# A change to a kernel

A Trainium2 kernel in raw Bass. Each change is traced through the code before it is run; then its result is given, and at the end why.

## The inputs

From the reference program:

~~~python
D_MODEL = 1024
BATCH = 1
SEQ = 1024
DEPTH = 2
DEC_BATCH = 1
DEC_SEQ = 256
PAST_LEN = 128
N_EVEN = (DEPTH + 1) // 2
N_ODD = DEPTH // 2
RW_HEADS = 8
RW_HEAD_DIM = 64
RW_WIDTH = RW_HEADS * RW_HEAD_DIM
RW_DECAY_RANK = 64
RW_ICLR_RANK = 64
RW_GATE_RANK = 128
RW_COLS = 3 * RW_WIDTH + 2 * RW_DECAY_RANK + 2 * RW_ICLR_RANK + RW_GATE_RANK
RW_GN_EPS = 64e-5
GD_HEADS = 4
GD_HEAD_DIM = 128
GD_WIDTH = GD_HEADS * GD_HEAD_DIM
GD_CONV = 5
GD_CHUNK = 64
GD_NORM_EPS = 1e-6
GD_COLS = 4 * GD_WIDTH + 4 * GD_HEADS
AB_COLS = RW_COLS + GD_COLS
AB_OUT = RW_WIDTH + GD_WIDTH
AT_Q_HEADS = 16
AT_KV_HEADS = 4
AT_GROUP = AT_Q_HEADS // AT_KV_HEADS
AT_HEAD_DIM = 64
AT_WINDOW = 128
AT_BLOCK = 128
AT_COLS = (AT_Q_HEADS + 2 * AT_KV_HEADS) * AT_HEAD_DIM
ROPE_DIM = AT_HEAD_DIM // 4
ROPE_THETA = 500000.0
N_EXPERTS = 32
N_GROUPS = 8
EXPERTS_PER_GROUP = N_EXPERTS // N_GROUPS
GROUP_SCORE_TOP = 2
TOP_K = 2
MOE_FF = 256
MOE_BLOCK = 128
ALPHA = (2 * DEPTH) ** 0.25
~~~

The reference program's inputs, by name, type and shape:

~~~text
x_prompt: float32 [1, 1024, 1024]
x_sample: float32 [1, 256, 1024]
c_prompt: float32 [1, 1024]
c_sample: float32 [1, 1024]
ada_w: float32 [2, 2, 1024, 3072]
ada_b: float32 [2, 2, 3072]
ln_g: float32 [2, 2, 1024]
ln_b: float32 [2, 2, 1024]
ab_w_in: float32 [1, 1024, 3984]
rw_mu: float32 [1, 1920]
rw_w0: float32 [1, 2, 512]
rw_w_up: float32 [1, 2, 64, 512]
rw_a0: float32 [1, 2, 512]
rw_a_up: float32 [1, 2, 64, 512]
rw_g_up: float32 [1, 128, 512]
rw_k_k: float32 [1, 512]
rw_k_a: float32 [1, 512]
rw_r_k: float32 [1, 8, 64]
rw_gn_g: float32 [1, 512]
rw_gn_b: float32 [1, 512]
gd_conv: float32 [1, 5, 1536]
gd_A_log: float32 [1, 2, 4]
gd_dt_bias: float32 [1, 2, 4]
gd_norm_g: float32 [1, 128]
ab_w_out: float32 [1, 1024, 1024]
at_w_in: float32 [1, 1024, 1536]
at_sink: float32 [1, 16]
at_w_out: float32 [1, 1024, 1024]
router_w: float32 [1024, 32]
router_bias: float32 [32]
moe_w_gate: float32 [2, 32, 1024, 256]
moe_w_up: float32 [2, 32, 1024, 256]
moe_w_down: float32 [2, 32, 256, 1024]
~~~

## The kernel

This version passes the check below. Parts that the changes do not touch are left out, as marked.

~~~python
import math
from contextlib import ExitStack
import concourse.bass as bass
import numpy as np
from concourse import mybir
F32 = mybir.dt.float32
I32 = mybir.dt.int32
U32 = mybir.dt.uint32
ALU = mybir.AluOpType
ACT = mybir.ActivationFunctionType
AX = mybir.AxisListType
ds = bass.ds
P = 128
# ... lines 14 to 17 left out
TILES = T // P
TP = S_PROMPT // P
SEQ_TILES = ((0, TP), (TP, TILES))
# ... lines 21 to 24 left out
RW_W = RW_H * RW_N
GD_H, GD_N = 4, 128
GD_W = GD_H * GD_N
RW_GN_EPS = 64e-5
GD_NORM_EPS = 1e-6
AT_H, AT_KV, AT_N = 16, 4, 64
# ... lines 31 to 33 left out
E, GROUPS, PER = 32, 8, 4
FF = 256
OVER = 20
MAX_OVER = T // P
BLOCKS = E + OVER
CONST = {}
# ... lines 40 to 44 left out
    CONST[_name] = slice(_at, _at + _w)
    _at += _w
CONST_W = _at
DECAY = math.exp(-0.5)
NEG = -1e30
# ... lines 50 to 130 left out
def ada_modulation(nc, a):
# ... lines 132 to 136 left out
    with Phase(nc, "ada") as ph:
# ... lines 138 to 140 left out
        pick = ph.sb("pick", [P, 2, 2])
# ... lines 142 to 146 left out
        bank = ph.banks(8)
# ... lines 148 to 246 left out
def input_projection(nc, a):
# ... lines 248 to 250 left out
    with Phase(nc, "inp") as ph:
# ... lines 252 to 267 left out
        bank = ph.banks(8)
# ... lines 269 to 282 left out
        with nc.Block() as block:
# ... lines 284 to 431 left out
            def _(dve):
# ... lines 433 to 440 left out
                for q, (first, last) in enumerate(SEQ_TILES):
                    with dve.Fori(first // 2, last // 2) as p:
                        for j in range(2):
                            dve.wait_ge(xt, 2 * p + (j + 3))
                            at = dve.snap((2 * p + j) * P)
                            for k in range(KC):
                                ins = nc.vector.tensor_scalar(hT[:, k, ds(at, P)],
# ... lines 448 to 538 left out
def per_head(col, n):
    return col.unsqueeze(2).broadcast_to([P, col.shape[1], n])
# ... lines 541 to 543 left out
class BlockSolve:
# ... lines 545 to 547 left out
        self.S = ph.sb("S_diag", [P, 8, 32])
        self.N = ph.sb("N_lane", [P, 8 * self.PAD])
        self.Dinv = ph.sb("Dinv", [P, 8, 16])
        self.X = [ph.sb(f"X_lane{d}", [P, 8, 32]) for d in range(2)]
        self.W = ph.sb("W_lane", [P, 8, 32])
# ... lines 553 to 561 left out
        (r0, c0), (r1, c1), (r2, c2) = ((2, 1), (1, 0), (2, 0)) if d == 0 else ((0, 1), (1, 2), (0, 2))
# ... lines 563 to 581 left out
    def rows(self, dve, link, d, n):
        block, c0, s0 = (n, 0, 0) if d == 0 else (7 - n, 8 - n, 32 - 4 * n)
        X, W, at = self.X[d], self.W, 32 * c0 + 4 * block
# ... lines 585 to 594 left out
def rwkv_mixer(nc, a):
    zt, zf, y_out, bonus_out = a["zt"], a["zf"], a["rw_y"], a["rw_bonus"]
    C0, C1 = CONST["ident"].start, CONST["mask_k1"].stop
    NT = 2 * TILES
    with Phase(nc, "rwkv") as ph:
        cf = ph.sb("consts", [P, C1 - C0])
# ... lines 601 to 627 left out
        X = ph.sb("X", [P, 2, 8, P])
# ... lines 629 to 636 left out
        bank = ph.banks(8)
# ... lines 638 to 641 left out
        cst, rk_l, n_sum, n_root, rr_r, raw, th_r, cum, half, dec_r, ec_r, ops, kdir_r, ik_r, b_sum, zeroed, zero_st, scaled = (
# ... lines 643 to 653 left out
        def row_of(i):
            t = i // 2
            lo, hi = SEQ_TILES[t >= TP]
# ... lines 657 to 663 left out
        with nc.Block() as block:
# ... lines 665 to 710 left out
            def _(pe):
# ... lines 712 to 742 left out
                def products(i, kind, pairs):
# ... lines 744 to 750 left out
                    for q in pairs:
                        for e in range(2):
                            if kind == 1 and q == 2:
                                pe.wait_ge(prod_ev, 8 * i + (3 if e else 1))
                            part = slice(64 * e, 64 * e + 64)
# ... lines 756 to 770 left out
                def level5_apply(i):
                    hi, lo = lower(i % 2)[0:2]
# ... lines 773 to 784 left out
                def level6(i):
                    hi, lo = lower(i % 2)[2:4]
# ... lines 787 to 791 left out
                def level6_apply(i):
                    hi, lo = lower(i % 2)[2:4]
# ... lines 794 to 798 left out
                def from_state(i, part):
# ... lines 800 to 808 left out
                    for q in range(4):
                        pe.matmul(b[:, q * P:(q + 1) * P], arT[:, i % 3, q, part, :], Hp[:, d, q, :], start=q == 0, stop=False,
                                  skip_group_check=True)
# ... lines 812 to 824 left out
                def out_and_state(i):
                    pe.wait_ge(u_ev, i + 1)
                    for q in range(4):
                        for e in range(2):
                            c = (2 * q + e) * 64
                            mm = pe.matmul(bank[0][:, c:c + 64], BP[:, i % 3, e, q, 1, :], Un[:, c:c + 64], start=False, stop=True,
                                           skip_group_check=True)
# ... lines 832 to 867 left out
            def _(act):
# ... lines 869 to 879 left out
                def place(i):
# ... lines 881 to 908 left out
                def level5_apply(i):
                    d = i % 2
                    hi, lo = (1, 0) if d == 0 else (2, 3)
# ... lines 912 to 921 left out
                def level6(i):
                    hi = lower(i % 2)[2]
# ... lines 924 to 927 left out
                def level6_apply(i):
                    hi, lo = lower(i % 2)[2:4]
# ... lines 930 to 939 left out
                def decays(i):
# ... lines 941 to 950 left out
                    act.activation(ec[:, i % 5], bank[3][:, 0:4], ACT.Exp, bias=bias[:, 6:7]).then_inc(ec_r, 1)
                for s in range(-4, NT):
# ... lines 953 to 959 left out
                    if have(s):
                        act.wait_ge(u_mm, s + 1)
                        act.activation(Un[:], bank[1][:], ACT.Copy, scale=-1.0).then_inc(u_ev, 1)
# ... lines 963 to 984 left out
            def _(pool):
                pool.memset(X[:], 0.0).then_inc(cleared, 1)
# ... lines 987 to 1003 left out
                def clear(i):
                    hi, lo = (1, 0) if i % 2 == 0 else (2, 3)
                    pool.wait_ge(y6_mm, i + 1)
                    pool.wait_ge(n_root, min(i + 4, NT))
                    pool.memset(X[quad(hi), i % 2, :, quad(lo)], 0.0).then_inc(x_clear, 1)
# ... lines 1009 to 1018 left out
            def _(dve):
# ... lines 1020 to 1026 left out
                def state_scaled(i):
# ... lines 1028 to 1033 left out
                    dve.tensor_tensor(Hp[:, d], H[:, d], per_head(ec[:, i % 5], P), ALU.mult).then_inc(hp, 1)
# ... lines 1035 to 1041 left out
                def masked(i, kind):
# ... lines 1043 to 1048 left out
                    for q in (0, 2):
                        for e in range(2):
                            dst = (BP[:, i % 3, e, q:q + 2] if kind == 0 else KP[:, i % 2, e, q:q + 2])
                            dve.wait_ge(prod, 8 * i + (4 * kind + q + e + 1))
                            dve.tensor_tensor(dst.rearrange("p q a t -> p q (a t)"), heads(product_bank(kind, e, q)[:], 256),
                                              const(mask).unsqueeze(1).broadcast_to([P, 2, 256]), ALU.mult).then_inc(prod_ev, 1)
                def state(i):
# ... lines 1056 to 1062 left out
                    dve.tensor_tensor(H[:, d], H[:, d], per_head(ec[:, i % 5], P), ALU.mult).then_inc(h_done, 1)
# ... lines 1064 to 1085 left out
                def bonus_sum(i):
# ... lines 1087 to 1090 left out
                    dve.tensor_reduce(bonus[:, i % 2], heads(rr[:], 64), AX.X, ALU.add).then_inc(b_sum, 1)
                def block_solve(i, d):
# ... lines 1093 to 1107 left out
                    dve.transpose(solve.O[:].rearrange("p c h r -> p (c h r)"),
                                  solve.X[d][:].rearrange("p c t -> p (c t)")).then_inc(solved, 1)
# ... lines 1110 to 1131 left out
def deltanet_mixer(nc, a):
# ... lines 1133 to 1135 left out
    NT, C = TILES, 8 * TILES
    with Phase(nc, "delta") as ph:
        cf = ph.sb("consts", [P, CONST_W])
# ... lines 1139 to 1154 left out
        W = ph.sb("W", [P, 2, GD_W])
# ... lines 1156 to 1161 left out
        S = ph.sb("S", [P, 8, P])
        X = ph.sb("X", [P, 2, 8, P])
# ... lines 1164 to 1166 left out
        bank = ph.banks(8)
# ... lines 1168 to 1186 left out
        def mirror(i):
            first, last = SEQ_TILES[i >= TP]
# ... lines 1189 to 1191 left out
        with nc.Block() as block:
            @block.sync
            def _(sp):
# ... lines 1195 to 1197 left out
                sp.dma_start(cf[:], a["const_f"]).then_inc(cst, 16)
# ... lines 1199 to 1224 left out
            def _(pe):
# ... lines 1226 to 1234 left out
                def g_rows(i):
# ... lines 1236 to 1239 left out
                    for d in range(2):
                        for h in range(4):
                            pe.matmul(bank[6 + d][:, h * P:(h + 1) * P], gb[:, 4 * d + h, :], const("incl"), start=True, stop=False,
                                      skip_group_check=True)
                            mm = pe.matmul(bank[6 + d][:, h * P:(h + 1) * P], ident, const("floor"), start=False, stop=True,
                                           skip_group_check=True)
                        mm.then_inc(grow, 1)
                def turned(i, which):
                    j = i % 2
                    for n in which:
                        part, d = n // 2, n % 2
# ... lines 1251 to 1369 left out
            def _(act):
                by_d = lambda t: t.rearrange("p (i d h) -> p d i h", d=2, h=4)
                act.wait_ge(ab_l, 16 * 3)
                act.activation(neg_a[:], neg_a[:], ACT.Exp).then_inc(e_r, 1)
                act.wait_ge(x_r, 1)
                act.activation(t8[:, 1], t8[:, 1], ACT.Exp, scale=-1.0).then_inc(e_r, 1)
                act.activation(t8[:, 2], t8[:, 2], ACT.Exp, scale=-1.0).then_inc(e_r, 1)
# ... lines 1377 to 1381 left out
                act.activation(eg[:, 0:2], gc[:], ACT.Exp).then_inc(eg_r, 1)
                act.wait_ge(small, 1)
                act.activation(eg[:, 2], eg[:, 2], ACT.Exp).then_inc(eg_r, 1)
# ... lines 1385 to 1387 left out
                def spread(i):
                    if i > 0:
                        act.wait_ge(grow, 2 * i)
                    act.activation(gb[:], g[:, 8 * i:8 * i + 8].unsqueeze(2).broadcast_to([P, 8, P]), ACT.Copy).then_inc(gb_r, 1)
# ... lines 1392 to 1399 left out
                def turned(i, which):
                    for n in which:
                        part, d = n // 2, n % 2
# ... lines 1403 to 1406 left out
                        act.activation(kqT[:, i % 4, 4 * d:4 * d + 4, part, :], heads(bank[b][:], P), ACT.Copy).then_inc(tr_ev, 1)
                def place(i):
# ... lines 1409 to 1419 left out
                def stack(i):
# ... lines 1421 to 1423 left out
                    for b in range(4):
                        act.activation(solve.S[quad(b)], BP[quad(b), i % 3, :, 0, quad(b)], ACT.Copy, scale=-1.0).then_inc(stacked, 1)
                def level5(i):
                    if i > 0:
                        act.wait_ge(x64_mm, 3 * i)
                    for e in range(2):
                        act.wait_ge(y5_mm, 2 * i + e + 1)
                        for n in range(2):
                            r, c = 2 * n + 1, 2 * n
                            act.activation(Y5[quad(r), 4 * e:4 * e + 4, quad(c)], heads(bank[4 + e][quad(r), :], P)[:, :, quad(c)],
                                           ACT.Copy, scale=-1.0).then_inc(y5_ev, 1)
# ... lines 1435 to 1445 left out
                def level6(i):
# ... lines 1447 to 1449 left out
                    act.activation(Y6[64:128], heads(bank[6][64:128, :], 64), ACT.Copy, scale=-1.0).then_inc(y6_ev, 1)
# ... lines 1451 to 1453 left out
                def solved_copy(i):
# ... lines 1455 to 1457 left out
                    for d in range(2):
                        act.wait_ge(w_mm, 2 * i + d + 1)
                        for h in range(4):
                            act.activation(W2[:, d, h * P:(h + 1) * P], bank[d][:, h * P:(h + 1) * P], ACT.Copy,
                                           scale=col(keep, i, 4 * d + h)).then_inc(w2_ev, 1)
                        act.activation(W[:, d], bank[d][:], ACT.Copy).then_inc(w_ev, 1)
# ... lines 1464 to 1488 left out
            def _(pool):
                pool.memset(X[:], 0.0).then_inc(cleared, 1)
# ... lines 1491 to 1493 left out
                def clear(i):
# ... lines 1495 to 1499 left out
                    pool.memset(X[quad(1), i % 2, :, quad(0)], 0.0).then_inc(x_clear, 1)
                rows512 = zt.rearrange("t (c n) -> (t c) n", n=GD_W)
                def gather(dst, part, i, sem):
                    pool.indirect_dma_start(out=dst, out_offset=None, in_=rows512,
                                            in_offset=bass.IndirectOffsetOnAxis(ap=back[:, part, i:i + 1], axis=0)).then_inc(sem, 16)
# ... lines 1505 to 1534 left out
            def _(dve):
# ... lines 1536 to 1553 left out
                dve.sem_inc(ln_r, 1)
                dve.wait_ge(ln_r, 2)
                link(dve.scalar_tensor_tensor(t8[:, 0], t8[:, 0], 0.0, t8[:, 1], ALU.max, ALU.add))
                dve.tensor_tensor(g[:].rearrange("p (i c) -> p i c", c=8), t8[:, 0].rearrange("p (i c) -> p i c", c=8),
                                  neg_a[:].unsqueeze(1).broadcast_to([P, TILES, 8]), ALU.mult).then_inc(g_r, 1)
# ... lines 1559 to 1566 left out
                dve.sem_inc(s_r, 2)
                def right_side(i):
# ... lines 1569 to 1573 left out
                    for d in range(2):
                        dve.wait_ge(ks_mm, 2 * i + d + 1)
                        for h in range(4):
                            ins = dve.scalar_tensor_tensor(rhs[:, d, h * P:(h + 1) * P], bank[d][:, h * P:(h + 1) * P],
                                                           col(neg, i, 4 * d + h), kv[:, j, d, GD_W + h * P:GD_W + (h + 1) * P],
                                                           ALU.mult, ALU.add)
                        ins.then_inc(rhs_r, 1)
                    for d in range(2):
                        dve.wait_ge(qs_mm, 2 * i + d + 1)
                        dve.tensor_tensor(heads(qs[:, d], P), heads(bank[2 + d][:], P),
                                          per_head(eg[:, 0, 8 * i + 4 * d:8 * i + 4 * d + 4], P), ALU.mult).then_inc(qs_r, 1)
                def masked(i):
# ... lines 1586 to 1589 left out
                    for n, b in enumerate((4, 5, 7, 6)):
                        dve.wait_ge(prod, 4 * i + n + 1)
                        dve.tensor_tensor(BP[:, i % 3, 2 * n:2 * n + 2], bank[b][:].rearrange("p (h a t) -> p h a t", h=2, a=2),
                                          DD[:, 2 * n:2 * n + 2].unsqueeze(2).broadcast_to([P, 2, 2, P]), ALU.mult).then_inc(prod_ev, 1)
                def state(i):
                    if i == TP - 1:
                        dve.wait_ge(s_mm, 2 * i + 2)
                        link(dve.memset(S[:], 0.0))
                        dve.sem_inc(s_r, 2)
                    else:
                        for d in range(2):
                            dve.wait_ge(s_mm, 2 * i + d + 1)
                            dve.wait_ge(qs_mm, 2 * i + 2)
                            for h in range(4):
                                ins = dve.scalar_tensor_tensor(S[:, 4 * d + h], S[:, 4 * d + h], col(eg[:, 1], i, 4 * d + h),
                                                               bank[d][:, h * P:(h + 1) * P], ALU.mult, ALU.add)
                            ins.then_inc(s_r, 1)
# ... lines 1607 to 1615 left out
                def block_solve(i):
# ... lines 1617 to 1628 left out
                    dve.transpose(solve.O[:].rearrange("p c h r -> p (c h r)"),
                                  solve.X[0][:].rearrange("p c t -> p (c t)")).then_inc(solved, 1)
# ... lines 1631 to 1640 left out
                        state(s)
                        out(s)
def mod_row(a, m, q, part):
    return a["mod"][m, q:q + 1, part * D:(part + 1) * D].broadcast_to([P, D])
def close_mixer(nc, a, layer):
    x_in, x_out, h_out = a["x_in" if layer == 0 else "x_mid2"], a["x_mid"], a["h_rows"]
    w_dram = (a["ab_w_out"] if layer == 0 else a["at_w_out"])[0]
# ... lines 1648 to 1653 stand in the diff
        w_out = ph.sb("w_out", [P, KC, D])
        grow = ph.sb("grow", [P, 2, D])
        ln = ph.sb("ln", [P, 2, D])
        lncol = ph.sb("lncol", [P, 2, KC])
        mcol = ph.sb("mcol", [P, 2, 2, KC])
        gcol = ph.sb("gcol", [P, 2, 2, KC])
        x = ph.sb("x", [P, 3, D])
# ... lines 1661 to 1669 left out
        rw = ph.sb("rw", [P, KC, E])
        rb = ph.sb("rb", [P, E])
        sc = ph.sb("sc", [P, 2, W])
        r6 = ph.sb("r6", [P, 6, NT * GROUPS])
        r8 = ph.sb("r8", [P, 3, NT * GROUPS])
        r32 = ph.sb("r32", [P, 2, W])
        r4 = ph.sb("r4", [P, 6, NT * PER])
        r1 = ph.sb("r1", [P, 4, NT])
        one = ph.sb("one", [P, 2, TILES + 1, E])
        gate, dest_i, blk_i, idx = a["gates"], a["dest"], a["blk"], a["idx"]
        gsum = ph.sb("gsum", [P, TILES])
        upto = ph.sb("upto", [P, TILES + 1, E])
        place = ph.sb("place", [P, TILES + 1, E])
        nb = ph.sb("nb", [P, 4, E])
        cmp = ph.sb("cmp", [P, BLOCKS, E])
# ... lines 1685 to 1702 left out
        bank = ph.banks(8)
        cst, ln_l, w_l, router_l, grow_l, cols_r, vec, vec_a, vec_c, own = (ph.sem(n) for n in (
# ... lines 1705 to 1709 left out
        out_mm, taken, x2_r, var_r, root, rec_r, n_r, x1_r, n_tr, h_ev, lg, b_tr, b_ev, sg = (ph.sem(n) for n in (
# ... lines 1711 to 1713 left out
        pos_in, pos_mm, hot_r, idx_mm = (ph.sem(n) for n in ("one_hots_ready", "pos_mm", "places_ready", "idx_mm"))
# ... lines 1715 to 1719 left out
        with nc.Block() as block:
            @block.sync
            def _(sp):
                sp.dma_start(cf[:], a["const_f"][:, 0:CONST["ident"].stop]).then_inc(cst, 16)
# ... lines 1724 to 1759 left out
                sp.dma_start(rw[:], a["router_w"].rearrange("(k p) n -> p k n", p=P)).then_inc(router_l, 16)
                sp.dma_start(rb[:], a["router_bias"].rearrange("(a n) -> a n", a=1).broadcast_to([P, E])).then_inc(router_l, 16)
                sp.dma_start(tok[:], a["const_tok"]).then_inc(router_l, 16)
# ... lines 1763 to 1765 left out
            def _(pe):
# ... lines 1767 to 1800 left out
                def router(i):
                    pe.wait_ge(h_ev, i + 1)
                    for k in range(KC):
                        mm = pe.matmul(bank[6][:, E * i:E * (i + 1)], hT[:, i % 2, k, :], rw[:, k, :], start=k == 0, stop=k == KC - 1)
                    mm.then_inc(lg, 1)
# ... lines 1806 to 1819 left out
                for s in range(0, NT + 2):
# ... lines 1821 to 1824 left out
                    if have(s - 2):
                        if s == 2:
                            pe.wait_ge(router_l, 48)
                        router(s - 2)
                    if have(s):
                        project(s, 1)
                    if have(s + 1):
                        turn_cat(s + 1)
                    if have(s - 1):
                        turn_n(s - 1)
# ... lines 1835 to 1843 stand in the diff
                for n in range(2 * NT):
                    mm = pe.matmul(bank[1][:, 0:BLOCKS], at_pos[:, n, :], in_blk[:, n, :], start=n == 0, stop=n == 2 * NT - 1)
                mm.then_inc(idx_mm, 1)
            @block.scalar
            def _(act):
                act.wait_ge(cst, 16 * (5 if layer == 0 else 1))
                def squares(i):
                    if layer:
# ... lines 1852 to 1864 left out
                def normalise(i):
# ... lines 1866 to 1869 left out
                    for n in range(RW_H):
                        act.activation(yn[:, j, 64 * n:64 * n + 64], yo[:, r, 0, 0, 64 * n:64 * n + 64], ACT.Identity,
                                       scale=hs[:, j, n:n + 1], bias=nm[:, j, 1, n:n + 1]).then_inc(yn_r, 1)
                def copy_cat(i):
                    if i > 1:
                        act.wait_ge(out_mm, 2 * (i - 1))
                    for c in range(2):
                        act.wait_ge(cat_tr, 2 * i + c + 1)
                        act.activation(catT[:, i % 2, 4 * c:4 * c + 4].rearrange("p k t -> p (k t)"), bank[c][:], ACT.Copy,
                                       scale=ng[:, 0:1] if c == 1 and layer == 0 else 1.0).then_inc(cat_ev, 1)
                def norm_rows(i):
# ... lines 1881 to 1886 left out
                    act.activation(n_[:, i % 2], x2[:], ACT.Identity, scale=mv[:, i % 2, 2:3], bias=mv[:, i % 2, 3:4]).then_inc(n_r, 1)
                def shifted(i):
# ... lines 1889 to 1892 left out
                    for k in range(KC):
                        ins = act.activation(hT[:, i % 2, k], bank[4 + k // 4][:, (k % 4) * P:(k % 4 + 1) * P], ACT.Identity,
                                             scale=gcol[:, q, 0, k:k + 1], bias=gcol[:, q, 1, k:k + 1])
                    ins.then_inc(h_ev, 1)
# ... lines 1897 to 1900 left out
                    for c in range(2):
                        act.wait_ge(b_tr, 2 * i + c + 1)
                        act.activation(h[:, j, c * 512:(c + 1) * 512], bank[c][:], ACT.Copy).then_inc(b_ev, 1)
                for i in range(2):
                    squares(i)
                    normalise(i)
                copy_cat(0)
# ... lines 1908 to 1913 stand in the diff
                        rows_back(s - 2)
                    if have(s + 2):
                        normalise(s + 2)
                    if have(s + 1):
                        copy_cat(s + 1)
                    if have(s - 1):
                        if s == 1:
# ... lines 1921 to 1927 stand in the diff
                jlink = Chain(dve, vec_a)
                clink = Chain(dve, vec_c)
                dve.wait_ge(cst, 16 * (5 if layer == 0 else 1))
                rank = cf[:, CONST["rank"]]
                def means(i):
                    if layer:
                        return
# ... lines 1935 to 1941 left out
                    jlink(dve.tensor_reduce(nm[:, j, 1], heads(ys, 64), AX.X, ALU.add))
# ... lines 1943 to 1950 left out
                def scales(i):
# ... lines 1952 to 1955 left out
                    jlink(dve.reciprocal(hs[:, j], hs[:, j]))
                    dve.tensor_tensor(nm[:, j, 1], nm[:, j, 0], hs[:, j, 0:RW_H], ALU.mult).then_inc(hrec, 1)
                def joined(i):
# ... lines 1959 to 1963 left out
                    jlink(dve.tensor_tensor(heads(v[:, r], 64), heads(v[:, r], 64), per_head(bon[:, r, 0], 64), ALU.mult))
# ... lines 1965 to 1971 left out
                    for n in range(GD_H):
                        cols = slice(P * n, P * n + P)
                        ins = dve.scalar_tensor_tensor(cat[:, j, RW_W + P * n:RW_W + P * n + P], yo[:, r, 1, 0, cols],
# ... lines 1975 to 1977 left out
                def residual(i):
# ... lines 1979 to 1981 left out
                    for c in range(2):
                        cols = slice(c * 512, (c + 1) * 512)
# ... lines 1984 to 1993 left out
                def scaled(i):
                    j = i % 2
                    dve.wait_ge(root, i + 1)
                    clink(dve.reciprocal(mv[:, j, 2:3], mv[:, j, 2:3]))
# ... lines 1998 to 2005 left out
                def columns():
                    dve.wait_ge(ln_l, 16 * 8)
                    link(dve.tensor_scalar(mcol[:, :, 0], mcol[:, :, 0], 1.0, None, ALU.add))
                    for q in range(2):
                        link(dve.tensor_tensor(gcol[:, q, 0], lncol[:, 0], mcol[:, q, 0], ALU.mult))
                        link(dve.tensor_tensor(gcol[:, q, 1], lncol[:, 1], mcol[:, q, 0], ALU.mult))
                        link(dve.tensor_tensor(gcol[:, q, 1], gcol[:, q, 1], mcol[:, q, 1], ALU.add))
# ... lines 2013 to 2061 stand in the diff
                joined(0)
                means(1)
                variances(1)
                scales(1)
                for s in range(0, NT + 1):
                    if s == 0:
                        columns()
                    if have(s - 1):
                        residual(s - 1)
                    if have(s + 2):
                        means(s + 2)
                    if have(s - 1):
                        scaled(s - 1)
                    if have(s + 1):
                        joined(s + 1)
                    if have(s + 2):
                        variances(s + 2)
                    if have(s - 1):
# ... lines 2080 to 2096 stand in the diff
                more(dve.tensor_tensor(cmp[:, 0:MAX_OVER].rearrange("p m e -> p e m"), per_head(nb[:, 0], MAX_OVER),
                                       rank[:, 1:1 + MAX_OVER].unsqueeze(1).broadcast_to([P, E, MAX_OVER]), ALU.is_gt))
                more(dve.tensor_reduce(nb[:, 1], cmp[:, 0:MAX_OVER].rearrange("p m e -> p e m"), AX.X, ALU.add))
                more(dve.tensor_tensor_scan(nb[:, 2], cf[:, CONST["ones"]][:, 0:E], nb[:, 1], 0.0, ALU.mult, ALU.add))
                more(dve.tensor_tensor(nb[:, 3], nb[:, 2], nb[:, 1], ALU.subtract))
                more(dve.tensor_tensor(nb[:, 3], nb[:, 3], rank[:, 0:E], ALU.subtract))
                more(dve.tensor_scalar(nb[:, 3], nb[:, 3], float(E - 1), float(P), ALU.add, ALU.mult))
                more(dve.tensor_scalar(upto[:, 0:TILES], place[:, 0:TILES], float(P), None, ALU.is_ge))
                more(dve.tensor_tensor(upto[:, 0:TILES], upto[:, 0:TILES], nb[:, 3].unsqueeze(1).broadcast_to([P, TILES, E]), ALU.mult))
                more(dve.tensor_tensor(place[:, 0:TILES], place[:, 0:TILES], upto[:, 0:TILES], ALU.add))
                more(dve.tensor_scalar(nb[:, 0], rank[:, 0:E], float(P), None, ALU.mult))
                more(dve.tensor_tensor(place[:, 0:TILES], place[:, 0:TILES], nb[:, 0].unsqueeze(1).broadcast_to([P, TILES, E]), ALU.add))
                for c in range(2):
                    more(dve.tensor_tensor(one[:, c, 0:TILES], one[:, c, 0:TILES], place[:, 0:TILES], ALU.mult))
                    more(dve.tensor_reduce(dest[:, c], one[:, c, 0:TILES], AX.X, ALU.add))
                places = dest[:].rearrange("p c t -> p (c t)")
                past = cmp[:].rearrange("p b e -> p (b e)")[:, 0:2 * NT * (BLOCKS + 1)].rearrange("p (n b) -> p n b", b=BLOCKS + 1)
                more(dve.tensor_tensor(past, places.unsqueeze(2).broadcast_to([P, 2 * NT, BLOCKS + 1]),
                                       cf[:, CONST["steps"]].unsqueeze(1).broadcast_to([P, 2 * NT, BLOCKS + 1]), ALU.is_ge))
                more(dve.tensor_tensor(in_blk[:], past[:, :, 0:BLOCKS], past[:, :, 1:BLOCKS + 1], ALU.subtract))
                more(dve.tensor_reduce(lane[:, 0], past[:, :, 1:BLOCKS + 1], AX.X, ALU.add))
                more(dve.scalar_tensor_tensor(lane[:, 1], lane[:, 0], -float(P), places, ALU.mult, ALU.add))
                more(dve.tensor_tensor(at_pos[:], lane[:, 1].unsqueeze(2).broadcast_to([P, 2 * NT, P]),
                                       cf[:, CONST["lane"]].unsqueeze(1).broadcast_to([P, 2 * NT, P]), ALU.is_equal))
                for c in range(2):
                    more(dve.tensor_tensor(in_blk[:, NT * c:NT * c + NT], in_blk[:, NT * c:NT * c + NT], per_head(tok[:], BLOCKS), ALU.mult))
                dve.sem_inc(hot_r, 1)
                more(dve.tensor_copy(dest_i[:], dest[:]))
                more(dve.tensor_tensor(cmp[:, 0:OVER], nb[:, 2].unsqueeze(1).broadcast_to([P, OVER, E]), per_head(rank[:, 0:OVER], E), ALU.is_le))
                more(dve.tensor_reduce(blk[:, 0, 0:OVER], cmp[:, 0:OVER], AX.X, ALU.add))
                more(dve.tensor_scalar(blk[:, 1, 0:OVER], blk[:, 0, 0:OVER], float(E - 1), None, ALU.min))
                more(dve.tensor_copy(blk[:, 1, OVER:OVER + 1], nb[:, 2, E - 1:E]))
                more(dve.tensor_copy(blk_i[:, 0:OVER + 1], blk[:, 1, 0:OVER + 1]))
                dve.wait_ge(idx_mm, 1)
                more(dve.tensor_scalar(past[:, 0, 0:BLOCKS], bank[1][:, 0:BLOCKS], 0.25, None, ALU.add))
                more(dve.tensor_copy(idx[:], past[:, 0, 0:BLOCKS]))
# ... lines 2133 to 2146 left out
def experts(nc, a, layer):
    wg, wu, wd = (a[n][layer] for n in ("moe_w_gate", "moe_w_up", "moe_w_down"))
    with Phase(nc, f"moe{layer}") as ph:
# ... lines 2150 to 2156 left out
        sg = ph.sb("sg", [P, 2, FF])
# ... lines 2158 to 2160 left out
        bank = ph.banks(8)
# ... lines 2162 to 2170 left out
        def both_sections(eng, body):
            body(0, E)
            more = eng.value_load(blk[0:1, OVER:OVER + 1], min_val=0, max_val=OVER)
# ... lines 2174 to 2177 left out
        with nc.Block() as block:
            @block.sync
            def _(sp):
                sp.dma_start(ident[:], a["const_f"][:, CONST["ident"]]).then_inc(cst, 16)
                def body(first, count):
                    with sp.Fori(first // 2, (first + count) // 2) as p:
                        for j in range(2):
# ... lines 2185 to 2187 left out
                            sp.dma_start(wgu[:, j, :, 0, :], wg[ds(e, 1)].rearrange("a (k p) n -> p (a k) n", p=P)).then_inc(w_l[j], 16)
# ... lines 2189 to 2191 left out
            def _(pool):
                def body(first, count):
                    with pool.Fori(first // 2, (first + count) // 2) as p:
                        for j in range(2):
# ... lines 2196 to 2198 left out
                            pool.sem_inc(own, 1)
# ... lines 2200 to 2203 left out
            def _(pe):
                pe.wait_ge(cst, 16)
                pe.sem_inc(x_tr, 2)
                pe.sem_inc(y_mm, 4)
                pe.sem_inc(gu_mm, 2)
# ... lines 2209 to 2258 left out
            def _(act):
                act.sem_inc(xt_ev, 2)
                act.sem_inc(ht_ev, 1)
                act.sem_inc(y_ev[0], 1)
                act.sem_inc(y_st[0], 16)
                act.sem_inc(y_st[1], 16)
# ... lines 2265 to 2269 left out
                def silu(b, j):
                    act.wait_ge(gu_mm, b + 3)
                    act.activation(sg[:, j], bank[2 + j][:, 0:FF], ACT.Silu).then_inc(sg_r, 1)
# ... lines 2273 to 2290 left out
                def body(first, count):
# ... lines 2292 to 2313 left out
                    for j in range(2):
                        act.wait_ge(y_st[j], 16 * ((first + count) // 2 + 1))
                both_sections(act, body)
            @block.vector
            def _(dve):
                dve.sem_inc(y_ev[1], 1)
                def hidden(b, j):
                    dve.wait_ge(sg_r, b + 1)
                    dve.tensor_tensor(hid[:, j], sg[:, j], bank[2 + j][:, FF:2 * FF], ALU.mult).then_inc(hid_r, 1)
# ... lines 2323 to 2339 left out
def combine(nc, a):
    NT = TILES
    with Phase(nc, "comb") as ph:
# ... lines 2343 to 2355 left out
        with nc.Block() as block:
# ... lines 2357 to 2389 left out
            def _(act):
                def weigh(i):
                    r = i % 3
                    act.wait_ge(y_l[r], 32 * (i // 3) + 32)
                    act.activation(y[:, r, 0], y[:, r, 0], ACT.Copy, scale=gates[:, 0, i:i + 1]).then_inc(weighed, 1)
                def norm_rows(i):
# ... lines 2396 to 2399 left out
                    act.activation(t[:, r], t[:, r], ACT.Identity, scale=mv[:, r, 2:3], bias=mv[:, r, 3:4]).then_inc(n_r, 1)
# ... lines 2401 to 2454 left out
def combine_project(nc, a):
    NT = TILES
    with Phase(nc, "cq") as ph:
# ... lines 2458 to 2476 left out
        bank = ph.banks(8)
# ... lines 2478 to 2490 left out
        with nc.Block() as block:
            @block.sync
            def _(sp):
# ... lines 2494 to 2506 left out
                sp.dma_start(ident[:], a["const_f"][:, CONST["ident"]]).then_inc(cols_l, 16)
# ... lines 2508 to 2584 left out
            def _(act):
                def weigh(i):
                    act.wait_ge(y_l[i % 2], 32 * (i // 2) + 32)
                    act.activation(y[:, i % 2, 0], y[:, i % 2, 0], ACT.Copy, scale=gates[:, 0, i:i + 1]).then_inc(weighed, 1)
                def norm_rows(i):
# ... lines 2590 to 2593 left out
                    act.activation(t[:, j], t[:, j], ACT.Identity, scale=mv[:, j, 2:3], bias=mv[:, j, 3:4]).then_inc(n_r, 1)
# ... lines 2595 to 2605 left out
                def store(i):
                    j = i % 2
                    for c in range(3):
                        act.wait_ge(tr, 3 * i + c + 1)
                        dst = (qT[:, j, 0:4], qT[:, j, 4:8], kT[:, j])[c]
                        act.activation(dst.rearrange("p k t -> p (k t)"), bank[5 + c][:], ACT.Copy,
                                       scale=AT_N ** -0.5 if c < 2 else 1.0).then_inc(tr_ev, 1)
# ... lines 2613 to 2636 left out
            def _(dve):
# ... lines 2638 to 2675 left out
                def scale_shift(i):
# ... lines 2677 to 2680 left out
                    for k in range(KC):
                        ins = dve.tensor_scalar(hT[:, j, k], bank[k // 4][:, (k % 4) * P:(k % 4 + 1) * P],
                                                scol[:, q, 1, k:k + 1], scol[:, q, 0, k:k + 1], ALU.mult, ALU.add)
                    ins.then_inc(h_ev, 1)
# ... lines 2685 to 2718 left out
def window_attention(nc, a):
    W3 = 3 * P
    with Phase(nc, "attn") as ph:
# ... lines 2722 to 2734 left out
        bank = ph.banks(8)
# ... lines 2736 to 2742 left out
        with nc.Block() as block:
            @block.sync
            def _(sp):
# ... lines 2746 to 2748 left out
                for j in range(2):
# ... lines 2750 to 2753 left out
                    if j == 0:
                        sp.dma_start(ident[:], a["const_f"][:, CONST["ident"]]).then_inc(cst, 16)
# ... lines 2756 to 2774 left out
            def _(pe):
                pe.wait_ge(cst, 32)
                pe.wait_ge(cleared, 2)
                pe.sem_inc(o_mm, 2)
                pe.sem_inc(t_mm, 4)
# ... lines 2780 to 2923 left out
~~~

## The check

Each version is built for the chip and then run in the instruction-level simulator with its race detector on. The run must end, and the outputs must be finite and agree with the reference within bounds. A version can fail by a data race, a semaphore race, a deadlock, NaN or inf, wrong values, a read of memory that it has not written, or a refusal by the build. The simulator fills memory that was never written with NaN and refuses most reads of bytes that still belong to an earlier tile.

## Change 1, to the kernel above

~~~diff
--- before.py
+++ after.py
@@ -1648,6 +1648,7 @@
     m = 2 * layer
     NT, W = TILES, TILES * E
     HN = RW_H + GD_H
+    EARLY = NT - 1
     with Phase(nc, f"close{layer}") as ph:
         cf = ph.sb("consts", [P, CONST["ident"].stop])
         tok = ph.sb("tok", [P, TILES])
@@ -1835,9 +1836,7 @@
                 pe.wait_ge(pos_in, 1)
                 pe.wait_ge(b_ev, 2 * NT)
                 pe.matmul(bank[0][:, 0:TILES * E], cf[:, CONST["before"]],
-                          one[:, 0, 0:TILES].rearrange("p t e -> p (t e)"), start=True, stop=False, skip_group_check=True)
-                pe.matmul(bank[0][:, 0:TILES * E], cf[:, CONST["before"]],
-                          one[:, 1, 0:TILES].rearrange("p t e -> p (t e)"), start=False, stop=False, skip_group_check=True)
+                          place[:, 0:TILES].rearrange("p t e -> p (t e)"), start=True, stop=False, skip_group_check=True)
                 pe.matmul(bank[0][:, 0:(TILES + 1) * E], cf[:, CONST["ones"]], upto[:].rearrange("p t e -> p (t e)"),
                           start=False, stop=True, skip_group_check=True).then_inc(pos_mm, 1)
                 pe.wait_ge(hot_r, 1)
@@ -1908,6 +1907,9 @@
                 for s in range(0, NT + 2):
                     if have(s - 1):
                         norm_rows(s - 1)
+                    if s == NT:
+                        act.wait_ge(lg, EARLY)
+                        act.activation(sc[:, 0, 0:EARLY * E], bank[6][:, 0:EARLY * E], ACT.Exp, scale=-1.0).then_inc(sg, 1)
                     if have(s + 2):
                         squares(s + 2)
                     if have(s - 2):
@@ -1921,7 +1923,7 @@
                             act.wait_ge(cols_r, 1)
                         shifted(s - 1)
                 act.wait_ge(lg, NT)
-                act.activation(sc[:, 0], bank[6][:, 0:W], ACT.Exp, scale=-1.0).then_inc(sg, 1)
+                act.activation(sc[:, 0, EARLY * E:W], bank[6][:, EARLY * E:W], ACT.Exp, scale=-1.0).then_inc(sg, 1)
             @block.vector
             def _(dve):
                 link = Chain(dve, vec)
@@ -2013,49 +2015,57 @@
                     dve.sem_inc(cols_r, 1)
                     dve.wait_ge(grow_l, 32)
                     link(dve.tensor_scalar(grow[:], grow[:], 1.0, None, ALU.add))
-                def route():
-                    dve.wait_ge(router_l, 48)
-                    dve.wait_ge(sg, 1)
+                def route(part, lo, hi):
+                    dve.wait_ge(sg, part + 1)
+                    nt = hi - lo
                     by_tile = lambda t, n: t.rearrange("p (t n) -> p t n", n=n)
-                    across = lambda c, n: c.unsqueeze(2).broadcast_to([P, NT, n])
-                    link(dve.tensor_scalar(sc[:, 0], sc[:, 0], 1.0, None, ALU.add))
-                    link(dve.reciprocal(sc[:, 0], sc[:, 0]))
-                    link(dve.tensor_tensor(by_tile(sc[:, 1], E), by_tile(sc[:, 0], E), rb[:].unsqueeze(1).broadcast_to([P, NT, E]), ALU.add))
-                    g4 = sc[:, 1].rearrange("p (g e) -> p g e", e=PER)
+                    across = lambda c, n: c.unsqueeze(2).broadcast_to([P, nt, n])
+                    we, wg, wp = slice(lo * E, hi * E), slice(lo * GROUPS, hi * GROUPS), slice(lo * PER, hi * PER)
+                    s0, s1 = sc[:, 0, we], sc[:, 1, we]
+                    best, first, pick = r8[:, 0, wg], r8[:, 1, wg], r8[:, 2, wg]
+                    raw, biased, hot = r4[:, 0, wp], r4[:, 1, wp], r4[:, 4, wp]
+                    m0, m1, m2, m3 = (r1[:, n, lo:hi] for n in range(4))
+                    link(dve.tensor_scalar(s0, s0, 1.0, None, ALU.add))
+                    link(dve.reciprocal(s0, s0))
+                    link(dve.tensor_tensor(by_tile(s1, E), by_tile(s0, E), rb[:].unsqueeze(1).broadcast_to([P, nt, E]), ALU.add))
+                    g4 = s1.rearrange("p (g e) -> p g e", e=PER)
                     pairs = [(e1, e2) for e1 in range(PER) for e2 in range(e1 + 1, PER)]
                     for n, (e1, e2) in enumerate(pairs):
-                        ins = dve.tensor_tensor(r6[:, n], g4[:, :, e1], g4[:, :, e2], ALU.add)
+                        ins = dve.tensor_tensor(r6[:, n, wg], g4[:, :, e1], g4[:, :, e2], ALU.add)
                     link(ins)
-                    link(dve.tensor_reduce(r8[:, 0], r6[:].rearrange("p a g -> p g a"), AX.X, ALU.max))
-                    link(dve.tensor_reduce(r1[:, 0], by_tile(r8[:, 0], GROUPS), AX.X, ALU.max))
-                    link(dve.tensor_tensor(by_tile(r8[:, 1], GROUPS), by_tile(r8[:, 0], GROUPS), across(r1[:, 0], GROUPS), ALU.is_equal))
-                    link(dve.scalar_tensor_tensor(by_tile(r8[:, 1], GROUPS), rank[:, 0:GROUPS].unsqueeze(1).broadcast_to([P, NT, GROUPS]), -64.0,
-                                                  by_tile(r8[:, 1], GROUPS), ALU.add, ALU.mult))
-                    link(dve.tensor_reduce(r1[:, 1], by_tile(r8[:, 1], GROUPS), AX.X, ALU.min))
-                    link(dve.tensor_tensor(by_tile(r8[:, 2], GROUPS), by_tile(r8[:, 1], GROUPS), across(r1[:, 1], GROUPS), ALU.is_equal))
-                    pick = per_head(r8[:, 2], PER)
-                    for n in range(2):
-                        ins = dve.tensor_tensor(r32[:, n].rearrange("p (g e) -> p g e", e=PER),
-                                                sc[:, n].rearrange("p (g e) -> p g e", e=PER), pick, ALU.mult)
+                    link(dve.tensor_reduce(best, r6[:, :, wg].rearrange("p a g -> p g a"), AX.X, ALU.max))
+                    link(dve.tensor_reduce(m0, by_tile(best, GROUPS), AX.X, ALU.max))
+                    link(dve.tensor_tensor(by_tile(first, GROUPS), by_tile(best, GROUPS), across(m0, GROUPS), ALU.is_equal))
+                    link(dve.scalar_tensor_tensor(by_tile(first, GROUPS), rank[:, 0:GROUPS].unsqueeze(1).broadcast_to([P, nt, GROUPS]), -64.0,
+                                                  by_tile(first, GROUPS), ALU.add, ALU.mult))
+                    link(dve.tensor_reduce(m1, by_tile(first, GROUPS), AX.X, ALU.min))
+                    link(dve.tensor_tensor(by_tile(pick, GROUPS), by_tile(first, GROUPS), across(m1, GROUPS), ALU.is_equal))
+                    for n, s in enumerate((s0, s1)):
+                        ins = dve.tensor_tensor(r32[:, n, we].rearrange("p (g e) -> p g e", e=PER),
+                                                s.rearrange("p (g e) -> p g e", e=PER), per_head(pick, PER), ALU.mult)
                     link(ins)
-                    for n in range(2):
-                        ins = dve.tensor_reduce(by_tile(r4[:, n], PER), r32[:, n].rearrange("p (t g e) -> p t e g", g=GROUPS, e=PER),
+                    for n, t in enumerate((raw, biased)):
+                        ins = dve.tensor_reduce(by_tile(t, PER), r32[:, n, we].rearrange("p (t g e) -> p t e g", g=GROUPS, e=PER),
                                                 AX.X, ALU.add)
                     link(ins)
                     for c in range(2):
-                        link(dve.tensor_reduce(r1[:, 2], by_tile(r4[:, 1], PER), AX.X, ALU.max))
-                        link(dve.tensor_tensor(by_tile(r4[:, 4], PER), by_tile(r4[:, 1], PER), across(r1[:, 2], PER), ALU.is_equal))
-                        link(dve.scalar_tensor_tensor(by_tile(r4[:, 4], PER), rank[:, 0:PER].unsqueeze(1).broadcast_to([P, NT, PER]), -64.0,
-                                                      by_tile(r4[:, 4], PER), ALU.add, ALU.mult))
-                        link(dve.tensor_reduce(r1[:, 3], by_tile(r4[:, 4], PER), AX.X, ALU.min))
-                        link(dve.tensor_tensor(by_tile(r4[:, 2 + c], PER), by_tile(r4[:, 4], PER), across(r1[:, 3], PER), ALU.is_equal))
+                        chosen, weight = r4[:, 2 + c, wp], r4[:, 5, wp]
+                        link(dve.tensor_reduce(m2, by_tile(biased, PER), AX.X, ALU.max))
+                        link(dve.tensor_tensor(by_tile(hot, PER), by_tile(biased, PER), across(m2, PER), ALU.is_equal))
+                        link(dve.scalar_tensor_tensor(by_tile(hot, PER), rank[:, 0:PER].unsqueeze(1).broadcast_to([P, nt, PER]), -64.0,
+                                                      by_tile(hot, PER), ALU.add, ALU.mult))
+                        link(dve.tensor_reduce(m3, by_tile(hot, PER), AX.X, ALU.min))
+                        link(dve.tensor_tensor(by_tile(chosen, PER), by_tile(hot, PER), across(m3, PER), ALU.is_equal))
                         if c == 0:
-                            link(dve.scalar_tensor_tensor(r4[:, 1], r4[:, 2], NEG, r4[:, 1], ALU.mult, ALU.add))
-                        link(dve.tensor_tensor(r4[:, 5], r4[:, 2 + c], r4[:, 0], ALU.mult))
-                        link(dve.tensor_reduce(gate[:, c], by_tile(r4[:, 5], PER), AX.X, ALU.add))
-                        link(dve.tensor_tensor(one[:, c, 0:NT].rearrange("p t (g e) -> p t g e", e=PER),
-                                               by_tile(r8[:, 2], GROUPS).unsqueeze(3).broadcast_to([P, NT, GROUPS, PER]),
-                                               by_tile(r4[:, 2 + c], PER).unsqueeze(2).broadcast_to([P, NT, GROUPS, PER]), ALU.mult))
+                            link(dve.scalar_tensor_tensor(biased, chosen, NEG, biased, ALU.mult, ALU.add))
+                        link(dve.tensor_tensor(weight, chosen, raw, ALU.mult))
+                        link(dve.tensor_reduce(gate[:, c, lo:hi], by_tile(weight, PER), AX.X, ALU.add))
+                        link(dve.tensor_tensor(one[:, c, lo:hi].rearrange("p t (g e) -> p t g e", e=PER),
+                                               by_tile(pick, GROUPS).unsqueeze(3).broadcast_to([P, nt, GROUPS, PER]),
+                                               by_tile(chosen, PER).unsqueeze(2).broadcast_to([P, nt, GROUPS, PER]), ALU.mult))
+                    link(dve.tensor_tensor(place[:, lo:hi], one[:, 0, lo:hi], one[:, 1, lo:hi], ALU.add))
+                    for t in range(lo, hi):
+                        link(dve.tensor_tensor(upto[:, t + 1], upto[:, t], place[:, t], ALU.add))
                 means(0)
                 variances(0)
                 scales(0)
@@ -2080,17 +2090,16 @@
                         kept(s - 1)
                     if have(s + 2):
                         scales(s + 2)
-                route()
+                dve.wait_ge(router_l, 48)
+                link(dve.memset(upto[:, 0], 0.0))
+                route(0, 0, EARLY)
+                route(1, EARLY, NT)
+                dve.sem_inc(pos_in, 1)
                 more = link
                 more(dve.tensor_tensor(gsum[:], gate[:, 0], gate[:, 1], ALU.add))
                 more(dve.reciprocal(gsum[:], gsum[:]))
                 for c in range(2):
                     more(dve.tensor_tensor(gate[:, c], gate[:, c], gsum[:], ALU.mult))
-                more(dve.memset(upto[:, 0], 0.0))
-                more(dve.tensor_tensor(place[:, 0:TILES], one[:, 0, 0:TILES], one[:, 1, 0:TILES], ALU.add))
-                for t in range(TILES):
-                    more(dve.tensor_tensor(upto[:, t + 1], upto[:, t], place[:, t], ALU.add))
-                dve.sem_inc(pos_in, 1)
                 dve.wait_ge(pos_mm, 1)
                 more(dve.tensor_copy(place[:].rearrange("p t e -> p (t e)"), bank[0][:, 0:(TILES + 1) * E]))
                 more(dve.tensor_scalar(nb[:, 0], place[:, TILES], 1.0 / P, None, ALU.mult))
~~~

### Trace

1. Hunks in order.
- `EARLY = NT - 1` is added, and with it the split at tile NT-1.
- PE: the two `before` matmuls over `one[:, 0]` and `one[:, 1]` become one over `place[:, 0:TILES]`. Bank 0 and semaphores `pos_in`, `b_ev`, `pos_mm` are involved.
- ACT: at `s == NT`, a new `wait_ge(lg, EARLY)` and an Exp from bank 6 columns 0 to EARLY*E into `sc[:, 0]`, incrementing `sg`.
- ACT tail: the Exp covers only columns EARLY*E to W and gives the second `sg` increment.
- DVE: `route(part, lo, hi)` works on slices of `sc`, `r6`, `r8`, `r32`, `r4`, `r1`, `gate`, `one`, and now also writes `place` and `upto`.
- DVE tail: `router_l` wait and `upto[:, 0]` memset come first, then two routes, then `pos_in`. The old place/upto block is removed.

2. Matmul algebra. Before: before·one0 + before·one1 + ones·upto. Now `place[:, lo:hi] = one0 + one1`, so before·place is the same sum. The entries are small integers in fp32 tiles, hence exact. The first matmul has `start=True` over TILES*E columns, which clears bank 0's bits and sets those columns. The second has `start=False` over (TILES+1)*E: it adds on the first TILES*E columns and overwrites the last E, whose bits are clear. The Trainium skill's PSUM page gives exactly this rule for a flagless matmul. The last E columns are ones·upto[TILES], as before.

3. Is `place` complete when PE reads it, and is it overwritten too early? `pe.wait_ge(pos_in, 1)` precedes the read, and `dve.sem_inc(pos_in, 1)` follows both routes. The final vector write is `link(dve.tensor_tensor(upto[:, t + 1], ...))`. The Chain body is left out, but `dve.sem_inc(cols_r, 1)` and the old `pos_in` increment use the same form after a link. The overwrite `tensor_copy(place..., bank[0]...)` sits behind `dve.wait_ge(pos_mm, 1)`, attached to the second matmul. Matmuls complete in program order, so the first has read `place` by then. The gsum and gate operations in between touch neither `place` nor `upto`.

4. Could the early Exp collide in bank 6 with `router(NT-1)`? The new wait passes at `lg` = NT-1, after routers 0 to NT-2. The next PE write there is `router(NT-1)`, which begins with `pe.wait_ge(h_ev, NT)`. That last count comes from `shifted(NT-1)`, called under `if have(s - 1)` at ACT trip s=NT. In this trip the order is norm_rows(NT-1), the early Exp, rows_back(NT-2), then shifted(NT-1). ACT is strict FIFO by the Trainium skill's PSUM page, and `ins.then_inc(h_ev, 1)` is attached to a later engine instruction on that same queue, whose completion comes behind the Exp's read. The PE write is therefore held until the read is over, although both touch one bank and all quadrants. The tail Exp waits `lg` = NT, after all writes. Closed by the `h_ev` wait.

5. Does `router(NT-1)`'s `start=True` harm what was read or accumulated? It clears bits of the bank, not data. Each earlier router group of KC matmuls is finished, so no open partial sum exists.

6. Does the early wait form a cycle? ACT at s=NT needs `lg` = NT-1, from `router(NT-2)` at PE trip s=NT. That needs `h_ev` = NT-1 from `shifted(NT-2)` in ACT trip NT-1, already past. In PE trip NT-1, `turn_n(NT-2)` needs norm_rows(NT-2), also trip NT-1. The project of tile NT-1 needs cat copied by `copy_cat(NT-1)` in ACT trip NT-2. Trip NT has no project or turn_cat, since `have(NT)` is for a tile beyond the range. PE lines 1821 to 1824 are left out; they stand before the router. A turn back of tile NT-2 there would use `b_tr`, which rows_back(NT-2) awaits later in ACT; the printed lines show no reverse need for anything ACT does after the early Exp. Middle trip, s=5: neither queue changes. First trips, s=0 and 1: unchanged. Last, s=NT+1: `router(NT-1)` runs after shifted(NT-1), and the tail Exp follows. No cycle is shown.

7. Can DVE hold up ACT in trip NT? `norm_rows(NT-1)` needs residual and scaled of NT-1, which DVE issues in its trip NT, before any route. Neither waits on `sg`. Route 0 needs `sg` 1 and route 1 needs 2; both increments come from ACT in order, each wait with one sole producer. `wait_ge(sg, part + 1)` cannot be met by a foreign increment.

8. While DVE processes `sc[:, 0, 0:EARLY*E]` in place, ACT may write `sc[:, 0, EARLY*E:W]`. Do the bytes meet? The slice `we` for part 0 ends at EARLY*E and the tail starts there: disjoint. `s1` is in row 1 of `sc`, not touched by ACT. Part 1 starts at EARLY*E after `sg` 2.

9. Slices and shapes. Part 0: nt = NT-1, we = 0:32(NT-1), wg = 0:8(NT-1), wp = 0:4(NT-1). Part 1: nt = 1, widths 32, 8, 4. `m0` is [P,1]; `across` gives [P,1,n]. `per_head(pick, PER)` takes `col.shape[1]` = 8 and yields [P,8,4], matching `r32[:, n, we]` split by groups. `r6[:, :, wg]` permutes to [P,8,6], reduced to [P,8] `best`. `gate[:, c, lo:hi]` gets [P,1] from [P,1,4]. The one-hot product is [P,1,8,4], with the same dimension count as before. All operands are SBUF fp32 on VectorE. No scratch buffer grows.

10. Per-tile mathematics. All reductions are inside a tile, so the split changes no value. `raw` is r4 row 0, `biased` row 1, `chosen` rows 2 and 3, `hot` row 4, `weight` row 5: the old indices. For c=0 the `NEG` update writes `biased` before the second maximum. `pick` remains r8 row 2. The unlinked loops (r6 pairs, r32, r4) write distinct rows and end in `link(ins)`, and their consumers follow.

11. Prefix. `link(dve.memset(upto[:, 0], 0.0))` precedes route 0. Part 0 writes upto[1] to upto[NT-1]; part 1 reads upto[NT-1] and writes upto[NT]. Tile counts 0 to TILES are all written before the `ones` matmul reads them. Each step is linked. `rb` is read after `dve.wait_ge(router_l, 48)`, moved ahead of both routes.

12. Names. The lambda's `t` is its own parameter, so the loop variable `t` does not disturb `by_tile`. `place`, `upto`, `one` and `gate` are never rebound in route. `first`, `pick`, `raw` and `hot` are local and assigned before use. The matmul's `place` is the close_mixer tensor, not a function.

13. Weighing. The riskiest new access is ACT's early read of bank 6 while PE still has one router group to write. It is closed by `pe.wait_ge(h_ev, i + 1)` at i = NT-1, whose increment lies behind the Exp on ACT's queue. The next risk, a cycle through the left-out PE lines, has no support in the printed waits. Values, counts, shapes and initialisation all agree. The forecast is a pass.

Verdict before the run: it passes the check (chance of passing: 90 in 100).

### Result

The version passed the check. It also gave the right result on a Trainium2 chip.

## Why change 1 passed

A near version failed with a data race:

~~~text
PsumBankConflict: PSUM bank conflict (core 0): Activation READ(close0__bank6) and the earlier PE WRITE(close0__bank6) both use PSUM bank 6, partitions 0-31, and nothing orders them: the earlier instruction is PE instruction #5554 and engine Activation is only synchronized with PE instructions through #5546.
Prior Instruction I-14388 :  PE Matmult out=[dt.float32@close0__bank6_set+256:[[512, 128], [1, 32]]] in=[dt.float32@close0__rw_set+224:[[256, 128], [1, 32]], dt.float32@close0__hT_set+896:[[2048, 128], [1, 128]]] start_tensor_calc=False stop_tensor_calc=True tile_size=(128, 128) tile_position=(0, 0)  update:S[close0__logits]++1
[cut]
~~~

From that version to this one:

~~~diff
--- before.py
+++ after.py
@@ -1649,5 +1649,5 @@
     NT, W = TILES, TILES * E
     HN = RW_H + GD_H
-    EARLY = NT - 2
+    EARLY = NT - 1
     with Phase(nc, f"close{layer}") as ph:
         cf = ph.sb("consts", [P, CONST["ident"].stop])
~~~

The riskiest access is ACT's early Exp on `bank[6]`, which PE is still filling in 32-column slices. Two lines bracket it. `act.wait_ge(lg, EARLY)` with `EARLY = NT - 1` puts `router(NT-2)` and everything earlier before the read. `pe.wait_ge(h_ev, i + 1)` holds `router(NT-1)` until `shifted(NT-1)`, which ACT issues after the Exp in trip `s == NT`. No router write is left unordered with the read.

With `EARLY = NT - 2` the wait does not cover `router(NT-2)`. That router's `h_ev` increment came from ACT's previous trip, so it can run beside the Exp. The message shows this: a matmul at `close0__bank6_set+256`, 32 columns wide, is tile 8 (256/32), and it carries `close0__logits++`. This is NT-2 if NT is 10. The line that sets T is left out, but `SEQ` + `DEC_SEQ` = 1280 rows would make ten tiles of 128. ACT was synchronized only through #5546, the write is #5554.

That early Exp would read only columns 0 to 255, so the elements are disjoint. The deciding rule, from the skill's PSUM page and the message, counts bank and quadrant, not address. The message names partitions 0-31.

The trace in hindsight. The forecast was right. Step 4 decided it: it found both edges, the `lg` count before the read and the `h_ev` count after it. Step 4 took `router(NT-1)` as the next PE write to bank 6 while parts of PE's code are left out, step 6 allowed for PE lines that are not printed, and step 7 spoke for `residual` with some of its lines missing. The pass settles these in the simulator, and the chip run gave the right result.

To carry over. When a PSUM read is moved ahead of the last writes to its bank, check every remaining writer on another engine that shares the bank and a quadrant with it: each must be ordered before the read, as by the reader's wait, or held until the read is over, as by an increment attached to the read or to a later engine instruction on its queue, even when its columns are disjoint.
